# A change to a kernel

A Trainium2 kernel in Tile. Each change is traced through the code before it is run; then its result is given, and at the end why.

## The inputs

From the reference program:

~~~python
D_MODEL = 1024
BATCH = 1
SEQ = 1024
DEPTH = 1
PLE_DIM = 256
LRU_WIDTH = D_MODEL
LRU_BLOCKS = 8
LRU_BLOCK = LRU_WIDTH // LRU_BLOCKS
CONV_WIDTH = 4
LRU_C = 8.0
GLA_HEADS = 4
GLA_DK = D_MODEL // 2 // GLA_HEADS
GLA_DV = D_MODEL // GLA_HEADS
GLA_GATE_RANK = 16
GLA_TAU = 16.0
GLA_CHUNK = 64
PEER_HEADS = 8
PEER_KEYS = 128
PEER_EXPERTS = PEER_KEYS * PEER_KEYS
PEER_TOPK = 16
PEER_QDIM = 128
PEER_HALF = PEER_QDIM // 2
PEER_TOKEN_BLOCK = 128
DN_ALPHA = (2.0 * DEPTH) ** 0.25
DN_BETA = (8.0 * DEPTH) ** -0.25
LN_EPS = 1e-5
RMS_EPS = 1e-6
IN_SPLITS = (LRU_WIDTH, LRU_WIDTH, GLA_HEADS * GLA_DK, GLA_HEADS * GLA_DK,
             GLA_HEADS * GLA_DV, GLA_HEADS * GLA_DV, GLA_GATE_RANK, D_MODEL, D_MODEL)
IN_WIDTH = sum(IN_SPLITS)
kernel_name = "hawk_gla_peer_deepnorm_hybrid"
_first_inputs = setup_inputs
~~~

The reference program's inputs, by name, type and shape:

~~~text
x: float32 [1, 1024, 1024]
p: float32 [1, 1, 1024, 256]
w_in: float32 [1, 1024, 7184]
conv_w: float32 [1, 4, 1024]
conv_b: float32 [1, 1024]
lru_wr: float32 [1, 8, 128, 128]
lru_br: float32 [1, 8, 128]
lru_wi: float32 [1, 8, 128, 128]
lru_bi: float32 [1, 8, 128]
lru_lambda: float32 [1, 1024]
gla_wf2: float32 [1, 16, 512]
gla_bf: float32 [1, 512]
gla_norm_g: float32 [1, 1024]
w_out: float32 [1, 1024, 1024]
ln1_g: float32 [1, 1024]
ln1_b: float32 [1, 1024]
peer_wq: float32 [1, 1024, 1024]
peer_subkeys: float32 [1, 8, 2, 128, 64]
peer_u: float32 [1, 16384, 1024]
peer_v: float32 [1, 16384, 1024]
ple_gate_w: float32 [1, 1024, 1024]
ple_proj_w: float32 [1, 256, 1024]
ln2_g: float32 [1, 1024]
ln2_b: float32 [1, 1024]
~~~

## The kernel

This version passes the check below. Parts that the changes do not touch are left out, as marked.

~~~python
from contextlib import ExitStack
import concourse.bass as bass
import concourse.tile as tile
from concourse import mybir
from concourse.masks import make_identity
from concourse._compat import with_exitstack
F32 = mybir.dt.float32
F32R = mybir.dt.float32r
BF16 = mybir.dt.bfloat16
I32 = mybir.dt.int32
U32 = mybir.dt.uint32
AF = mybir.ActivationFunctionType
ALU = mybir.AluOpType
AX = mybir.AxisListType
PSUM = bass.MemoryType.PSUM
P = 128
T = 1024
D = 1024
KD = D // P
HT = 512
UT = 256
NH = T // HT
TT = HT // P
HEADS = 8
TOPK = 16
NSEL = HEADS * TOPK
KEYS = 128
ALPHA = 2.0 ** 0.25
LN_EPS = 1e-5
RMS_EPS = 1e-6
# ... lines 31 to 36 stand in the diff
    nc = tc.nc
# ... lines 38 to 54 stand in the diff
    g_d = dram.tile([KEYS // 8, P, HT // 16, 8, 16], F32, name="g_d")
    sc_d = dram.tile([T // P, P, HEADS, 2 * KEYS], F32, name="sc_d")
    def pz(name):
        return ps.tile([P, 512], F32, name=name, tag="pz", bufs=3)
    ident = const.tile([P, P], F32, name="ident")
    make_identity(nc, ident)
    ones = mconst.tile([P, 1], F32, name="ones")
    nc.vector.memset(ones, 1.0)
    zeros_bf = mconst.tile([P, P], BF16, name="zeros_bf")
    nc.vector.memset(zeros_bf, 0.0)
    def load(name, src, shape):
        t = mconst.tile(shape, F32, name=name)
        nc.sync.dma_start(t, src)
        return t
    conv_w = load("conv_w", a["conv_w"], [P, 8, 4])
    conv_b = load("conv_b", a["conv_b"], [P, 8])
# ... lines 71 to 73 left out
    gla_bf = load("gla_bf", a["gla_bf"], [P, 4])
    gla_g = load("gla_norm_g", a["gla_norm_g"], [P, 8])
    wf2 = load("gla_wf2", a["gla_wf2"], [16, 512])
    wfl = load("w_flow", a["w_flow"], [P, KD, 16])
    subk = load("subkeys", a["subkeys"], [P, HEADS, KEYS])
    nc.vector.tensor_scalar(gla_g, gla_g, 0.5, None, op0=ALU.mult)
    def row_bcast(t, src):
        nc.sync.dma_start(t, bass.AP(tensor=src.tensor, offset=src.offset, ap=[[0, P], [1, D]]))
# ... lines 82 to 88 stand in the diff
    j32i = mconst.tile([P, 1], I32, name="j32i")
    nc.vector.tensor_single_scalar(j32i, jcol, 31, op=ALU.bitwise_and)
    irow = mconst.tile([P, 32], I32, name="irow")
    nc.gpsimd.iota(irow, pattern=[[1, 32]], base=0, channel_multiplier=0)
    lmask = mconst.tile([P, 6, 32], F32, name="lmask")
    jsh = mconst.tile([P, 1], I32, name="jsh")
    ish = mconst.tile([P, 32], I32, name="ish")
    jf = mconst.tile([P, 1], F32, name="jf")
    i_f = mconst.tile([P, 32], F32, name="i_f")
    for n, s in enumerate((16, 8, 4, 2, 1)):
        sh = s.bit_length() - 1
        nc.vector.tensor_single_scalar(jsh, j32i, sh, op=ALU.logical_shift_right)
# ... lines 101 to 115 left out
    c4 = mconst.tile([P, 8], F32, name="c4")
# ... lines 117 to 120 left out
    nc.scalar.activation(e0, e0, AF.Exp, scale=-1.0)
    nc.vector.tensor_scalar(e1, e0, 2.0, None, op0=ALU.add)
    nc.vector.reciprocal(e1, e1)
    nc.vector.tensor_mul(e0, e0, e1)
    nc.vector.tensor_mul(e1, e0, e0)
    nc.vector.memset(e2, 1.0 / 17.0)
    for n in (15, 13, 11, 9, 7, 5, 3, 1):
        nc.vector.tensor_mul(e2, e2, e1)
        nc.vector.tensor_scalar(e2, e2, 1.0 / n, None, op0=ALU.add)
    nc.vector.scalar_tensor_tensor(e2, e2, 2.0, e0, op0=ALU.mult, op1=ALU.mult)
# ... lines 131 to 140 stand in the diff
    def mm3(o, wh, wl, xh, xl, first, last):
        nc.tensor.matmul(o, wh, xh, start=first, stop=False)
        nc.tensor.matmul(o, wh, xl, start=False, stop=False)
        nc.tensor.matmul(o, wl, xh, start=False, stop=last)
    def weights(src, name, shape):
        raw = wpool.tile(shape, F32, name=f"raw_{name}", tag="wraw")
        nc.sync.dma_start(raw, src)
        h = wpool.tile(shape, F32R, name=f"wh_{name}", tag="wh")
        l = wpool.tile(shape, F32R, name=f"wl_{name}", tag="wl")
        split(h, l, raw)
        return h, l
    def matT(src, X, name):
        wh, wl = weights(src, name, [P, KD, P])
# ... lines 154 to 160 stand in the diff
        kk = kd // n
        W = [weights(src[:, j * kk:(j + 1) * kk], name, [P, kk, 256]) for j in range(n)]
        for c in range(TT):
# ... lines 164 to 172 stand in the diff
    nc.vector.memset(h_last, 0.0)
    S = []
    for h in range(4):
        s_t = mconst.tile([P, 256], F32, name=f"S{h}")
        nc.vector.memset(s_t, 0.0)
        S.append(s_t)
    def lru_block(hf, n, X, m):
        zx = lru.tile([P, 3 + HT], F32, name="zx")
# ... lines 181 to 225 stand in the diff
        split(wh, wl, wfl)
        o = pz("pfl")
        for k in range(KD):
            mm3(o[:16], wh[:, k], wl[:, k], X[0][:, k], X[1][:, k], k == 0, k == KD - 1)
        fl = gla.tile([16, HT], F32, name="fl")
        nc.scalar.activation(fl, o[:16], AF.Copy)
        return fl
    def gla_head(hf, h, X, fl, m):
        o = pz("pf")
        nc.tensor.matmul(o, wf2[:, h * P:(h + 1) * P], fl, start=True, stop=True)
# ... lines 236 to 249 stand in the diff
        o = matT(a["w_z"][20 + h], X, "zk")
        k_ = gla.tile([P, HT], F32, name="k_")
        nc.scalar.activation(k_, o, AF.Copy)
# ... lines 253 to 266 stand in the diff
        pb = pz("pb")
        for c in range(TT):
            nc.tensor.matmul(pb[:, c * P:(c + 1) * P], rn[:, c:c + 1].to_broadcast([P, P]), ident, start=True, stop=True)
# ... lines 270 to 275 stand in the diff
            tr = gla.tile([P, HT], F32, name="tr")
            nc.scalar.activation(tr, o, AF.Tanh, scale=0.5)
            nc.vector.scalar_tensor_tensor(tr, tr, 1.0, o, op0=ALU.add, op1=ALU.mult)
            nc.vector.tensor_mul(oT[:, e], oT[:, e], tr)
            o = matT(a["w_z"][48 + n], X, "gb")
            tb = gla.tile([P, HT], F32, name="tb", tag="tr")
# ... lines 282 to 309 stand in the diff
            else:
                nc.vector.tensor_mul(Qv[:, :, 0, :], Qv[:, :, 0, :], Pv[:, :, 1, s - 1:s].to_broadcast([P, nb, s]))
            nc.vector.tensor_mul(Pv[:, :, 1, :], Pv[:, :, 1, :], Pv[:, :, 0, s - 1:s].to_broadcast([P, nb, s]))
# ... lines 313 to 323 stand in the diff
            nc.tensor.matmul(A[0:64, 64:128], ks[64][:, c, :], qs[64][:, c, :], start=False, stop=False,
                             skip_group_check=True)
            for b in range(2):
                nc.tensor.matmul(A[64 * b:64 * b + 32, 64 * b + 32:64 * b + 64], ks[32][:, 2 * c + b, :],
                                 qs[32][:, 2 * c + b, :], start=False, stop=b == 1, skip_group_check=True)
            for n, s in enumerate((16, 8, 4, 2, 1, 0)):
                kk = ks[s] if s else k_
                qq = qs[s] if s else q
                for b in range(4):
                    bs = slice(c * P + 32 * b, c * P + 32 * b + 32)
                    nc.tensor.matmul(B[32 * b:32 * b + 32, n, :], kk[:, bs], qq[:, bs], start=True, stop=True,
                                     skip_group_check=True)
            Bm = gla.tile([P, 6, 32], F32, name="Bm")
            nc.vector.tensor_mul(Bm, B, lmask)
            Dg = gla.tile([P, 32], F32, name="Dg")
            nc.vector.tensor_reduce(Dg, Bm.rearrange("p l i -> p i l"), axis=AX.X, op=ALU.add)
            AT = gla.tile([P, 4, 32], F32, name="AT", bufs=2)
# ... lines 341 to 363 stand in the diff
        return h, l
    def mixer(hf):
        X = act_split("x")
        for k in range(KD):
            raw = wpool.tile([P, HT], F32, name="xraw", tag="wraw")
            nc.sync.dma_start(raw, a["xT"][:, k, hf * HT:(hf + 1) * HT])
            split(X[0][:, k], X[1][:, k], raw)
# ... lines 371 to 379 stand in the diff
    def layer_norm(y, o, g, b, w):
        st = small.tile([P, 2, 6], F32, name=f"st{w}")
        for j in range(2):
            nc.vector.bn_stats(st[:, j], y[:, j * 512:(j + 1) * 512])
        mv = small.tile([P, 2], F32, name=f"mv{w}")
        nc.vector.bn_aggr(mv, st)
        rs = small.tile([P, 1], F32, name=f"rs{w}")
        nc.scalar.activation(rs, mv[:, 1:2], AF.Sqrt, bias=eps_l)
        nc.vector.reciprocal(rs, rs)
        nc.vector.tensor_scalar(o, y, mv[:, 0:1], rs, op0=ALU.subtract, op1=ALU.mult)
        nc.vector.tensor_mul(o, o, g)
        nc.vector.tensor_add(o, o, b)
    def post(hf, m):
        M = act_split("m")
        for k in range(KD):
            nc.scalar.activation(M[0][:, k], m[:, k], AF.Copy, scale=0.5)
            nc.vector.scalar_tensor_tensor(M[1][:, k], m[:, k], 0.5, M[0][:, k], op0=ALU.mult, op1=ALU.subtract)
        y = gla.tile([P, TT, D], F32, name="y", tag="m")
        for c in range(TT):
            t0 = hf * HT + c * P
            nc.sync.dma_start(y[:, c], a["x"][t0:t0 + P])
        for j in range(4):
# ... lines 402 to 408 stand in the diff
        for c in range(TT):
            layer_norm(y[:, c], y[:, c], ln1_g, ln1_b, 1)
            nc.sync.dma_start(x1_d[hf * TT + c], y[:, c])
            for k4 in range(2):
                o = pz("pt")
                for k in range(4):
                    kk = 4 * k4 + k
                    nc.tensor.transpose(o[:, k * P:(k + 1) * P], y[:, c, kk * P:(kk + 1) * P], ident)
                ov = o.rearrange("p (k t) -> p k t", k=4)
                split(X[0][:, 4 * k4:4 * k4 + 4, c * P:(c + 1) * P], X[1][:, 4 * k4:4 * k4 + 4, c * P:(c + 1) * P], ov)
        if tap:
            tap(f"x1_{hf}", y)
        for h in range(HEADS):
# ... lines 422 to 424 left out
            sc = gla.tile([P, TT, 256], F32, name="sc_st", tag="v")
            o = [pz(f"psc{hp}") for hp in range(2)]
            for c in range(TT):
                ts = slice(c * P, (c + 1) * P)
                for hp in range(2):
                    pp = slice(64 * hp, 64 * hp + 64)
                    nc.tensor.matmul(o[hp][:, ts], qh[pp, ts], subk[pp, h], start=True, stop=True)
            for hp in range(2):
                nc.scalar.activation(sc[:, :, hp * KEYS:(hp + 1) * KEYS], o[hp].rearrange("p (c k) -> p c k", c=TT), AF.Copy)
            for c in range(TT):
                nc.sync.dma_start(sc_d[hf * TT + c, :, h], sc[:, c])
        E = []
        for k in range(2):
# ... lines 438 to 528 stand in the diff
        for s in range(NSEL):
            ug = gath.tile([P, D], F32, name="ug", tag="rows")
# ... lines 531 to 562 stand in the diff
        bt = gath.tile([P, D], F32, name="bt", tag="rows")
        nc.sync.dma_start(bt, base_d[ti])
        for e in range(2):
            es = slice(e * 512, (e + 1) * 512)
            nc.vector.scalar_tensor_tensor(bt[:, es], bt[:, es], 0.5, ffn[:, es], op0=ALU.mult, op1=ALU.add)
        layer_norm(bt, bt, ln2_g, ln2_b, 2)
        nc.sync.dma_start(out[ti * P:(ti + 1) * P], bt)
    def dense_gates(R, g_p, hps):
        for tb in range(HT // 16):
            T3 = R[tb * 16 // P]
            gs = g_p.tile([P, KEYS, 16], F32, name="gst", tag="g")
            for q in range(4):
                o = hps.tile([P, 4, KEYS], F32, name="pg", tag="h")
                for r in range(4):
                    t = (tb * 16 + q * 4 + r) % P
                    oj = g_p.tile([P, P], F32, name="oj", bufs=4)
                    nc.vector.tensor_scalar(oj, iota128, T3[:, 1, t:t + 1], None, op0=ALU.is_equal)
                    oi = g_p.tile([P, P], F32, name="oi", bufs=4)
                    nc.vector.tensor_scalar(oi, iota128, T3[:, 0, t:t + 1], T3[:, 2, t:t + 1], op0=ALU.is_equal,
# ... lines 582 to 587 stand in the diff
        with ExitStack() as dctx:
            g_p = dctx.enter_context(tc.tile_pool(name="g_p", bufs=2))
            d_p = dctx.enter_context(tc.tile_pool(name="d_p", bufs=3))
            hps = dctx.enter_context(tc.tile_pool(name="hps", bufs=2, space=PSUM))
            vps = dctx.enter_context(tc.tile_pool(name="vps", bufs=4, space=PSUM))
            acc = [d_p.tile([P, D], F32, name=f"acc{c}", bufs=1) for c in range(TT)]
            dense_gates(R, g_p, hps)
# ... lines 595 to 602 left out
            def load_g(g):
                G = []
# ... lines 605 to 609 left out
            def hidden(g, i, G):
                o = hps.tile([P, HT], F32, name="ph", tag="h")
                for n in range(2):
                    uh, ul = split_d(a["uT"][8 * g + i, :, 4 * n:4 * n + 4], "u", [P, 4, P])
                    for k in range(4):
                        mm3(o, uh[:, k], ul[:, k], X[0][:, 4 * n + k], X[1][:, 4 * n + k], n + k == 0, n * k == 3)
                w = d_p.tile([P, HT], F32, name="w", bufs=2)
                nc.scalar.activation(w, o, AF.Gelu)
                for q in range(2):
                    wq = w[:, 256 * q:256 * q + 256].rearrange("p (b t) -> p b t", t=16)
                    nc.vector.tensor_mul(wq, wq, G[q][:, :, i])
# ... lines 621 to 626 stand in the diff
                o = [vps.tile([P, 512], F32, name=f"pv{c}", tag="v") for c in range(TT)]
                for i in range(8):
                    r = (8 * g + i) * P
                    vh, vl = split_d(a["peer_v"][r:r + P, es], "v", [P, 512])
# ... lines 631 to 636 stand in the diff
                    else:
                        nc.vector.tensor_add(acc[c][:, es], acc[c][:, es], o[c])
            G = load_g(0)
            W = [hidden(0, i, G) for i in range(8)]
            for g in range(NG):
                value(g, W, 0)
                Wn = []
                if g + 1 < NG:
                    G = load_g(g + 1)
                    Wn += [hidden(g + 1, i, G) for i in range(RING - 8)]
                value(g, W, 1)
# ... lines 648 to 664 stand in the diff
        return np.ascontiguousarray(x)
    def cols(w, n):
        k = w.shape[0] // P
        return c(w.reshape(k, P, n, w.shape[1] // n).transpose(2, 1, 0, 3))
    g = {n: np.asarray(v) for n, v in i.items()}
    w = g["w_in"][0]
    o = {}
    o["xT"] = c(g["x"][0].T.reshape(KD, P, T).transpose(1, 0, 2))
    o["x"] = c(g["x"][0])
    o["w_z"] = cols(np.concatenate([w[:, :5120], w[:, 5136:]], axis=1), 56)
    o["w_flow"] = c(w[:, 5120:5136].reshape(KD, P, 16).transpose(1, 0, 2))
    o["conv_w"] = c(g["conv_w"][0].reshape(4, 8, P).transpose(2, 1, 0))
    for n in ("conv_b", "lru_br", "lru_bi", "lru_lambda", "gla_norm_g"):
# ... lines 678 to 685 stand in the diff
    o["ple_proj_w"] = cols(g["ple_proj_w"][0], 4)
    o["peer_wq"] = cols(g["peer_wq"][0], 8)
    for n in ("ln1_g", "ln1_b", "ln2_g", "ln2_b"):
        o[n] = c(g[n][0])
    o["subkeys"] = c(g["peer_subkeys"][0].transpose(1, 3, 0, 2).reshape(P, HEADS, KEYS))
    o["pT"] = c(g["p"][0, 0].T.reshape(2, P, T).transpose(1, 0, 2))
    o["uT"] = c(g["peer_u"][0].reshape(KEYS, KEYS, KD, P).transpose(0, 3, 2, 1))
# ... lines 693 to 711 left out
~~~

## The check

Each version is built for the chip and then run in the instruction-level simulator with its race detector on. The run must end, and the outputs must be finite and agree with the reference within bounds. A version can fail by a data race, a semaphore race, a deadlock, NaN or inf, wrong values, a read of memory that it has not written, or a refusal by the build. The simulator fills memory that was never written with NaN and refuses most reads of bytes that still belong to an earlier tile. Tile gives a tile its slot at its first write; tiles of one tag take their slots in the order in which the code first writes them, while other ready work may be reordered; a deadlock over slots is found when the kernel is built. The race detector takes semaphore waits and drains, with what follows from them, as order. Queue order serves between TensorE's matmuls and transposes, except in the row-tile case below; on another engine it does not order a compute instruction's write after an earlier compute instruction's read, whatever the distance. It also counts as data races, when nothing orders them, two engines on one PSUM bank and 32-partition quadrant, reads included; two matmuls from different row tiles of one tiling mode into one bank and quadrant; and two Pool instructions in which different Q7 cores both read or both write the same 16 partitions, the cores being counted from each operand's start partition. A wait on an engine's compute instruction covers its earlier compute instructions. Most reads of SBUF or PSUM bytes last written under another tensor's name are refused, padding included.

## Change 1, to the kernel above

~~~diff
--- before.py
+++ after.py
@@ -31,6 +31,8 @@
 NEG = -3.0e38
 ROWS = 6
 RING = 10
+RATE = (0.75, 0.5, 0.65)
+ORDER = "GABGAGAGBGAGBGBGG"
 LEVELS = (1, 2, 4, 8, 16, 32, 64)
 @with_exitstack
 def kernel_body(ctx: ExitStack, tc: tile.TileContext, a: dict, out: bass.AP, tap=None):
@@ -38,17 +40,18 @@
     const = ctx.enter_context(tc.tile_pool(name="const", bufs=1))
     acts = ctx.enter_context(tc.tile_pool(name="acts", bufs=1))
     peer = ctx.enter_context(tc.tile_pool(name="peer", bufs=1))
-    keep = ctx.enter_context(tc.tile_pool(name="keep", bufs=4))
+    keep = ctx.enter_context(tc.tile_pool(name="keep", bufs=3))
+    rt = ctx.enter_context(tc.tile_pool(name="rt", bufs=1))
     small = ctx.enter_context(tc.tile_pool(name="small", bufs=2))
     gath = ctx.enter_context(tc.tile_pool(name="gath", bufs=ROWS))
     ps_f = ctx.enter_context(tc.tile_pool(name="ps_f", bufs=1, space=PSUM))
     dram = ctx.enter_context(tc.tile_pool(name="dram", bufs=1, space=bass.MemoryType.DRAM))
     mctx = ctx.enter_context(ExitStack())
+    lru = mctx.enter_context(tc.tile_pool(name="lru", bufs=2))
+    gla = mctx.enter_context(tc.tile_pool(name="gla", bufs=1))
+    wpool = mctx.enter_context(tc.tile_pool(name="wpool", bufs=2))
     mconst = mctx.enter_context(tc.tile_pool(name="mconst", bufs=1))
-    wpool = mctx.enter_context(tc.tile_pool(name="wpool", bufs=2))
-    lru = mctx.enter_context(tc.tile_pool(name="lru", bufs=1))
-    gla = mctx.enter_context(tc.tile_pool(name="gla", bufs=1))
-    rt = mctx.enter_context(tc.tile_pool(name="rt", bufs=1))
+    psg = mctx.enter_context(tc.tile_pool(name="psg", bufs=1, space=PSUM))
     ps = mctx.enter_context(tc.tile_pool(name="ps", bufs=1, space=PSUM))
     x1_d = dram.tile([T // P, P, D], F32, name="x1_d")
     base_d = dram.tile([T // P, P, D], F32, name="base_d")
@@ -82,7 +85,7 @@
         return t
     iota128 = const.tile([P, P], F32, name="iota128")
     nc.gpsimd.iota(iota128, pattern=[[1, P]], base=0, channel_multiplier=0, allow_small_or_imprecise_dtypes=True)
-    iota16 = mconst.tile([P, TOPK], F32, name="iota16")
+    iota16 = const.tile([P, TOPK], F32, name="iota16")
     nc.gpsimd.iota(iota16, pattern=[[1, TOPK]], base=0, channel_multiplier=0, allow_small_or_imprecise_dtypes=True)
     jcol = mconst.tile([P, 1], I32, name="jcol")
     nc.gpsimd.iota(jcol, pattern=[[0, 1]], base=0, channel_multiplier=1)
@@ -131,10 +134,36 @@
     nc.vector.tensor_scalar(c4, lam, -1.0, 0.0, op0=ALU.mult, op1=ALU.max)
     nc.vector.tensor_add(c4, c4, e2)
     nc.vector.tensor_scalar(c4, c4, 4.0, None, op0=ALU.mult)
+    nz = mconst.tile([P, 8], F32, name="nz")
+    nc.vector.tensor_scalar(nz, c4, -2.0, None, op0=ALU.mult)
+    half = mconst.tile([P, 1], F32, name="half")
+    nc.vector.memset(half, 0.5)
+    minus1 = mconst.tile([P, 1], F32, name="minus1")
+    nc.vector.memset(minus1, -1.0)
+    ngla_bf = mconst.tile([P, 4], F32, name="ngla_bf")
+    nc.vector.tensor_scalar(ngla_bf, gla_bf, -1.0, None, op0=ALU.mult)
+    QS, KS = {}, {}
+    for lv in (1, 2, 4, 8, 16):
+        QS[lv] = mconst.tile([P, UT], F32, name=f"qs{lv}")
+        nc.gpsimd.memset(QS[lv], 0.0)
+        if lv > 1:
+            KS[lv] = mconst.tile([P, UT], F32, name=f"ks{lv}")
+            nc.gpsimd.memset(KS[lv], 0.0)
     eps_r = mconst.tile([P, 1], F32, name="eps_r")
     nc.vector.memset(eps_r, RMS_EPS)
     eps_l = const.tile([P, 1], F32, name="eps_l")
     nc.vector.memset(eps_l, LN_EPS)
+    flow = {"it": None, "credit": 0.0, "rate": 0.0, "routing": False}
+    def pump(t):
+        if flow["it"] is None:
+            return
+        flow["credit"] += t * flow["rate"]
+        while flow["credit"] > 0:
+            try:
+                flow["credit"] -= next(flow["it"])
+            except StopIteration:
+                flow["it"] = None
+                return
     def split(h, l, src):
         nc.scalar.activation(h, src, AF.Copy)
         nc.vector.tensor_tensor(l, src, h, op=ALU.subtract)
@@ -154,7 +183,10 @@
         o = pz(f"p{name}")
         for k in range(KD):
             mm3(o, wh[:, k], wl[:, k], X[0][:, k], X[1][:, k], k == 0, k == KD - 1)
+        pump(5.2)
         return o
+    def rows(X):
+        return [[x[:, k] for k in range(KD)] for x in X]
     def mat(src, X, name, kd, done):
         o = [pz(f"p{name}{c}").rearrange("p (c e) -> p c e", c=2) for c in range(TT // 2)]
         n = max(kd // 4, 1)
@@ -164,9 +196,10 @@
             ts = slice(c * P, (c + 1) * P)
             for k in range(kd):
                 wh, wl = W[k // kk]
-                mm3(o[c // 2][:, c % 2], X[0][:, k, ts], X[1][:, k, ts], wh[:, k % kk], wl[:, k % kk],
+                mm3(o[c // 2][:, c % 2], X[0][k][:, ts], X[1][k][:, ts], wh[:, k % kk], wl[:, k % kk],
                     k == 0, k == kd - 1)
             done(c, o[c // 2][:, c % 2])
+            pump(0.33 * kd)
     conv_tail = mconst.tile([P, 8, 3], F32, name="conv_tail")
     nc.vector.memset(conv_tail, 0.0)
     h_last = mconst.tile([P, 8], F32, name="h_last")
@@ -181,45 +214,50 @@
         nc.vector.tensor_copy(zx[:, :3], conv_tail[:, n])
         o = matT(a["w_z"][n], X, "zx")
         nc.scalar.activation(zx[:, 3:], o, AF.Copy)
+        ua = lru.tile([P, HT], F32, name="ua")
+        nc.scalar.activation(ua, o, AF.Identity, bias=conv_b[:, n:n + 1], scale=conv_w[:, n, 3:4])
         if hf + 1 < NH:
             nc.vector.tensor_copy(conv_tail[:, n], zx[:, HT:HT + 3])
-        wr = lru.tile([P, P], F32, name="wr", bufs=2)
-        wi = lru.tile([P, P], F32, name="wi", bufs=2)
-        nc.sync.dma_start(wr, a["lru_wr"][n])
-        nc.sync.dma_start(wi, a["lru_wi"][n])
-        ua = lru.tile([P, HT], F32, name="ua")
-        nc.vector.tensor_scalar(ua, zx[:, 3:], conv_w[:, n, 3:4], conv_b[:, n:n + 1], op0=ALU.mult, op1=ALU.add)
+        wri = lru.tile([P, 2, P], F32, name="wri")
+        nc.sync.dma_start(wri, a["lru_wri"][n])
         for j in (2, 1, 0):
             nc.vector.scalar_tensor_tensor(ua, zx[:, j:j + HT], conv_w[:, n, j:j + 1], ua, op0=ALU.mult, op1=ALU.add)
+        yield
         pr = pz("pr")
-        nc.tensor.matmul(pr, wr, ua, start=True, stop=True)
+        nc.tensor.matmul(pr, wri[:, 0], ua, start=True, stop=True)
         pi = pz("pi")
-        nc.tensor.matmul(pi, wi, ua, start=True, stop=True)
+        nc.tensor.matmul(pi, wri[:, 1], ua, start=True, stop=True)
+        pump(1.7)
         r = lru.tile([P, HT], F32, name="r")
         nc.scalar.activation(r, pr, AF.Sigmoid, bias=lru_br[:, n:n + 1])
         iu = lru.tile([P, HT], F32, name="iu")
         nc.scalar.activation(iu, pi, AF.Sigmoid, bias=lru_bi[:, n:n + 1])
         nc.vector.tensor_mul(iu, iu, ua)
+        c0 = lru.tile([P, HT], F32, name="c0", tag="gy")
+        nc.scalar.activation(c0, r, AF.Exp, scale=nz[:, n:n + 1])
         nc.scalar.activation(r, r, AF.Tanh, scale=c4[:, n:n + 1])
+        nc.scalar.activation(c0, c0, AF.Identity, bias=half, scale=0.5)
         c = lru.tile([P, HT], F32, name="c")
-        nc.vector.tensor_scalar(c, r, 1.0, None, op0=ALU.add)
-        nc.vector.reciprocal(c, c)
+        nc.vector.scalar_tensor_tensor(c, r, 1.0, c0, op0=ALU.add, op1=ALU.mult)
+        nc.vector.scalar_tensor_tensor(c, c, 2.0, c0, op0=ALU.subtract, op1=ALU.mult)
         nc.scalar.activation(r, r, AF.Sqrt)
-        nc.vector.scalar_tensor_tensor(iu, iu, 2.0, c, op0=ALU.mult, op1=ALU.mult)
+        nc.vector.scalar_tensor_tensor(iu, iu, -2.0, c, op0=ALU.mult, op1=ALU.mult)
         nc.vector.tensor_mul(iu, iu, r)
-        nc.vector.tensor_scalar(c, c, 2.0, -1.0, op0=ALU.mult, op1=ALU.add)
-        h = lru.tile([P, HT], F32, name="h")
-        nc.vector.tensor_tensor_scan(h, c, iu, h_last[:, n:n + 1], op0=ALU.mult, op1=ALU.add)
+        nc.scalar.activation(c, c, AF.Identity, bias=minus1, scale=-2.0)
+        nc.vector.tensor_tensor_scan(iu, c, iu, h_last[:, n:n + 1], op0=ALU.mult, op1=ALU.add)
         if hf + 1 < NH:
-            nc.vector.tensor_copy(h_last[:, n:n + 1], h[:, HT - 1:HT])
+            nc.vector.tensor_copy(h_last[:, n:n + 1], iu[:, HT - 1:HT])
+        yield
         o = matT(a["w_z"][8 + n], X, "zy")
         gy = lru.tile([P, HT], F32, name="gy")
         nc.scalar.activation(gy, o, AF.Gelu)
-        nc.vector.tensor_mul(h, h, gy)
+        nc.vector.tensor_mul(iu, iu, gy)
+        yield
         o = matT(a["w_z"][40 + n], X, "ga")
         tg = lru.tile([P, HT], F32, name="tg", tag="gy")
         nc.scalar.activation(tg, o, AF.Tanh, scale=0.5)
-        nc.vector.scalar_tensor_tensor(m[:, n], tg, 1.0, h, op0=ALU.add, op1=ALU.mult)
+        nc.vector.scalar_tensor_tensor(m[:, n], tg, 1.0, iu, op0=ALU.add, op1=ALU.mult)
+        yield
     def gla_flow(X):
         wh = gla.tile([P, KD, 16], F32R, name="wfh")
         wl = gla.tile([P, KD, 16], F32R, name="wfl_")
@@ -236,14 +274,17 @@
         al = gla.tile([P, HT], F32, name="al")
         ab = gla.tile([P, HT], F32, name="ab")
         nc.scalar.activation(ab, o, AF.Abs, bias=gla_bf[:, h:h + 1])
-        nc.vector.tensor_scalar(al, o, gla_bf[:, h:h + 1], 0.0, op0=ALU.add, op1=ALU.min)
+        nc.scalar.activation(al, o, AF.Relu, bias=ngla_bf[:, h:h + 1], scale=-1.0)
         nc.scalar.activation(ab, ab, AF.Exp, scale=-1.0)
         nc.scalar.activation(ab, ab, AF.Ln, bias=1.0)
-        nc.vector.tensor_sub(al, al, ab)
-        nc.scalar.activation(al, al, AF.Tanh, scale=1.0 / 32.0)
-        nc.vector.tensor_scalar(al, al, -1.0, 1.0, op0=ALU.mult, op1=ALU.add)
-        nc.vector.reciprocal(al, al)
-        nc.vector.tensor_scalar(al, al, 2.0, -1.0, op0=ALU.mult, op1=ALU.add)
+        nc.vector.tensor_add(al, al, ab)
+        c0 = gla.tile([P, HT], F32, name="c0", tag="tr")
+        nc.scalar.activation(c0, al, AF.Exp, scale=-1.0 / 16.0)
+        nc.scalar.activation(al, al, AF.Tanh, scale=-1.0 / 32.0)
+        nc.scalar.activation(c0, c0, AF.Identity, bias=half, scale=0.5)
+        nc.vector.scalar_tensor_tensor(al, al, 1.0, c0, op0=ALU.subtract, op1=ALU.mult)
+        nc.vector.scalar_tensor_tensor(al, al, 2.0, c0, op0=ALU.add, op1=ALU.mult)
+        nc.scalar.activation(al, al, AF.Identity, bias=minus1, scale=2.0)
         o = matT(a["w_z"][16 + h], X, "zq")
         q_ = gla.tile([P, HT], F32, name="q_")
         nc.scalar.activation(q_, o, AF.Copy, scale=128.0 ** -0.5)
@@ -253,14 +294,21 @@
         v = gla.tile([P, TT, 256], F32, name="v")
         def v_done(c, o):
             nc.scalar.activation(v[:, c], o, AF.Copy)
-        mat(a["w_v"][h], X, "zv", KD, v_done)
+        mat(a["w_v"][h], rows(X), "zv", KD, v_done)
+        yield
         oT = gla.tile([P, 2, HT], F32, name="oT")
-        pn = pz("pn")
         for u in range(HT // UT):
-            gla_unit(hf, h, u, al[:, u * UT:(u + 1) * UT], q_[:, u * UT:(u + 1) * UT], k_[:, u * UT:(u + 1) * UT],
-                     v[:, u * UT // P:(u + 1) * UT // P], oT[:, :, u * UT:(u + 1) * UT], pn)
+            yield from gla_unit(hf, h, u, al[:, u * UT:(u + 1) * UT], q_[:, u * UT:(u + 1) * UT],
+                                k_[:, u * UT:(u + 1) * UT], v[:, u * UT // P:(u + 1) * UT // P],
+                                oT[:, :, u * UT:(u + 1) * UT])
         if tap and hf == 0:
             tap(f"oT{h}", oT)
+        sq = gla.tile([P, 2, HT], F32, name="sq", tag="v")
+        nc.scalar.activation(sq, oT, AF.Square)
+        pn = pz("pn")
+        for g in range(TT):
+            for e in range(2):
+                nc.tensor.matmul(pn[:, g:g + 1], sq[:, e, g * P:(g + 1) * P], ones, start=e == 0, stop=e == 1)
         rn = gla.tile([P, TT], F32, name="rn")
         nc.scalar.activation(rn, pn[:, :TT], AF.Sqrt, bias=eps_r, scale=1.0 / 256.0)
         nc.vector.reciprocal(rn, rn)
@@ -270,6 +318,7 @@
         for e in range(2):
             n = 2 * h + e
             nc.vector.scalar_tensor_tensor(oT[:, e], oT[:, e], gla_g[:, n:n + 1], pb, op0=ALU.mult, op1=ALU.mult)
+        yield
         for e in range(2):
             n = 2 * h + e
             o = matT(a["w_z"][32 + n], X, "gr")
@@ -282,28 +331,27 @@
             nc.scalar.activation(tb, o, AF.Tanh, scale=0.5)
             nc.vector.scalar_tensor_tensor(oT[:, e], tb, 1.0, oT[:, e], op0=ALU.add, op1=ALU.mult)
             nc.vector.tensor_add(m[:, n], m[:, n], oT[:, e])
-    def gla_unit(hf, h, u, Pd, q, k_, v, oT, pn):
+        yield
+    def gla_unit(hf, h, u, Pd, q, k_, v, oT):
         qs, ks = {}, {}
         Qd = gla.tile([P, UT], F32, name="Qd")
         for s in LEVELS:
             nb = UT // (2 * s)
             Pv = Pd.rearrange("p (n two s) -> p n two s", two=2, s=s)
             Qv = Qd.rearrange("p (n two s) -> p n two s", two=2, s=s)
+            qv = q.rearrange("p (n two s) -> p n two s", two=2, s=s)
+            kv = k_.rearrange("p (n two s) -> p n two s", two=2, s=s)
             if s <= 16:
-                qs[s] = gla.tile([P, UT], F32, name=f"qs{s}")
-                nc.vector.tensor_mul(qs[s], q, Pd)
-                if s == 1:
-                    ks[s] = k_
-                else:
-                    ks[s] = gla.tile([P, UT], F32, name=f"ks{s}")
-                    nc.vector.tensor_mul(ks[s], k_, Qd)
+                qs[s] = QS[s]
+                ks[s] = KS[s] if s > 1 else k_
+                qo = qs[s].rearrange("p (n two s) -> p n two s", two=2, s=s)[:, :, 1, :]
+                ko = ks[s].rearrange("p (n two s) -> p n two s", two=2, s=s)[:, :, 0, :]
             else:
-                qs[s] = gla.tile([P, nb, s], F32, name=f"qs{s}")
-                ks[s] = gla.tile([P, nb, s], F32, name=f"ks{s}")
-                qv = q.rearrange("p (n two s) -> p n two s", two=2, s=s)
-                kv = k_.rearrange("p (n two s) -> p n two s", two=2, s=s)
-                nc.vector.tensor_mul(qs[s], qv[:, :, 1, :], Pv[:, :, 1, :])
-                nc.vector.tensor_mul(ks[s], kv[:, :, 0, :], Qv[:, :, 0, :])
+                qo = qs[s] = gla.tile([P, nb, s], F32, name=f"qs{s}")
+                ko = ks[s] = gla.tile([P, nb, s], F32, name=f"ks{s}")
+            nc.vector.tensor_mul(qo, qv[:, :, 1, :], Pv[:, :, 1, :])
+            if s > 1:
+                nc.vector.tensor_mul(ko, kv[:, :, 0, :], Qv[:, :, 0, :])
             if s == 1:
                 nc.vector.tensor_copy(Qv[:, :, 0, :], Pv[:, :, 1, :])
                 nc.vector.memset(Qv[:, :, 1, :], 1.0)
@@ -313,11 +361,11 @@
         qP = gla.tile([P, UT], F32, name="qP")
         nc.vector.tensor_mul(qP, q, Pd)
         nc.vector.tensor_mul(Qd, k_, Qd)
-        sq = gla.tile([P, 2, UT], F32, name="sq", tag="ab")
+        yield
         for c in range(UT // P):
             cs = slice(c * P, (c + 1) * P)
             g = u * (UT // P) + c
-            pA = ps.tile([P, 320], F32, name="pA", tag="pA")
+            pA = psg.tile([P, 320], F32, name="pA")
             A = pA[:, :P]
             B = pA[:, P:].rearrange("p (l i) -> p l i", i=32)
             nc.tensor.matmul(A, zeros_bf, zeros_bf, start=True, stop=False, skip_group_check=True)
@@ -341,23 +389,22 @@
             nc.vector.tensor_tensor(AT, Dg[:, None, :].to_broadcast([P, 4, 32]),
                                     bmask[:, :, None].to_broadcast([P, 4, 32]), op=ALU.mult)
             nc.vector.tensor_add(AT, AT, A.rearrange("p (b i) -> p b i", b=4))
-            po = ps.tile([P, 2, P], F32, name="po", tag="po")
+            po = psg.tile([P, 2, P], F32, name="po")
             for e in range(2):
                 es = slice(e * P, (e + 1) * P)
                 nc.tensor.matmul(po[:, e], S[h][:, es], qP[:, cs], start=True, stop=False)
                 nc.tensor.matmul(po[:, e], v[:, c, es], AT, start=False, stop=True)
             nc.scalar.activation(oT[:, :, cs], po, AF.Copy)
-            nc.scalar.activation(sq[:, :, cs], po, AF.Square)
-            for e in range(2):
-                nc.tensor.matmul(pn[:, g:g + 1], sq[:, e, cs], ones, start=e == 0, stop=e == 1, skip_group_check=True)
             if hf + 1 < NH or g + 1 < TT:
-                pk = ps.tile([P, 384], F32, name="pk", tag="pk")
+                pk = psg.tile([P, 384], F32, name="pk")
                 nc.tensor.transpose(pk[:, :P], Qd[:, cs], ident)
                 kT = gla.tile([P, P], F32, name="kT", bufs=2)
                 nc.scalar.activation(kT, pk[:, :P], AF.Copy)
                 nc.tensor.matmul(pk[:, P:], kT, v[:, c, :], start=True, stop=True)
                 nc.vector.scalar_tensor_tensor(S[h], S[h], Pd[:, (c + 1) * P - 1:(c + 1) * P], pk[:, P:],
                                                op0=ALU.mult, op1=ALU.add)
+            pump(2.5)
+            yield
     def act_split(name):
         h = acts.tile([P, KD, HT], F32R, name=f"{name}h", tag="acth")
         l = acts.tile([P, KD, HT], F32R, name=f"{name}l", tag="actl")
@@ -371,9 +418,13 @@
         m = gla.tile([P, KD, HT], F32, name="m")
         fl = gla_flow(X)
         for h in range(4):
-            lru_block(hf, 2 * h, X, m)
-            lru_block(hf, 2 * h + 1, X, m)
-            gla_head(hf, h, X, fl, m)
+            A = lru_block(hf, 2 * h, X, m)
+            B = lru_block(hf, 2 * h + 1, X, m)
+            G = gla_head(hf, h, X, fl, m)
+            for x in ORDER:
+                next({"A": A, "B": B, "G": G}[x])
+            for x in (A, B, G):
+                assert next(x, None) is None
         if tap:
             tap(f"m{hf}", m)
         return m
@@ -402,7 +453,7 @@
             js = slice(j * 256, (j + 1) * 256)
             def mix_done(c, o):
                 nc.vector.scalar_tensor_tensor(y[:, c, js], y[:, c, js], ALPHA, o, op0=ALU.mult, op1=ALU.add)
-            mat(a["w_out"][j], M, "mix", KD, mix_done)
+            mat(a["w_out"][j], rows(M), "mix", KD, mix_done)
         X = act_split("x1")
         ln1_g = row_bcast(gla.tile([P, D], F32, name="ln1_g", tag="v"), a["ln1_g"])
         ln1_b = row_bcast(gla.tile([P, D], F32, name="ln1_b", tag="oT"), a["ln1_b"])
@@ -438,91 +489,127 @@
             raw = wpool.tile([P, HT], F32, name="eraw", tag="wraw")
             nc.sync.dma_start(raw, a["pT"][:, k, hf * HT:(hf + 1) * HT])
             E.append(raw)
-        Eh = lru.tile([P, 2, HT], F32R, name="Eh", tag="h")
-        El = lru.tile([P, 2, HT], F32R, name="El", tag="c")
+        Eh = [gla.tile([P, HT], F32R, name=f"Eh{k}", tag=t) for k, t in ((0, "al"), (1, "ab"))]
+        El = [gla.tile([P, HT], F32R, name=f"El{k}", tag=t) for k, t in ((0, "q_"), (1, "k_"))]
         for k in range(2):
-            split(Eh[:, k], El[:, k], E[k])
+            split(Eh[k], El[k], E[k])
+        R = []
         for j in range(4):
             js = slice(j * 256, (j + 1) * 256)
+            if hf:
+                while flow["routing"]:
+                    next(flow["it"])
+                drain(route(hf * TT + j, True, R))
             tg = gla.tile([P, TT, 256], F32, name="tge", tag="oT")
             def gate_done(c, o):
                 nc.scalar.activation(tg[:, c], o, AF.Tanh, scale=0.5)
-            mat(a["ple_gate_w"][j], X, "plg", KD, gate_done)
+            mat(a["ple_gate_w"][j], rows(X), "plg", KD, gate_done)
             def proj_done(c, o):
                 nc.vector.scalar_tensor_tensor(tg[:, c], tg[:, c], 1.0, o, op0=ALU.add, op1=ALU.mult)
                 nc.vector.scalar_tensor_tensor(tg[:, c], y[:, c, js], 2.0 * ALPHA, tg[:, c], op0=ALU.mult, op1=ALU.add)
                 nc.sync.dma_start(base_d[hf * TT + c, :, js], tg[:, c])
             mat(a["ple_proj_w"][j], (Eh, El), "plp", 2, proj_done)
-        return X
+        return X, R
+    def drain(it):
+        for _ in it:
+            pass
     HG = 4
-    def route(ti, dense):
-        gate = keep.tile([P, NSEL], F32, name="gate")
-        keys = rt.tile([P, 2, NSEL], F32, name="keys")
+    def route(ti, dense, R):
+        flow["routing"] = True
+        gate = rt.tile([P, NSEL], F32, name="gate_d", tag="w") if dense else keep.tile([P, NSEL], F32, name="gate")
+        v16 = rt.tile([P, 2 * HEADS, TOPK], F32, name="v16")
+        i16 = rt.tile([P, 2 * HEADS, TOPK], U32, name="i16")
         for g in range(HEADS // HG):
             sc = rt.tile([P, 2 * HG, KEYS], F32, name="sc")
             nc.sync.dma_start(sc, sc_d[ti, :, g * HG:(g + 1) * HG].rearrange("p h (two k) -> p (h two) k", two=2))
-            v16 = rt.tile([P, 2 * HG, TOPK], F32, name="v16")
-            i16 = rt.tile([P, 2 * HG, TOPK], U32, name="i16")
-            for n in range(2 * HG):
-                nc.vector.max(v16[:, n, 0:8], sc[:, n])
-                nc.vector.max_index(i16[:, n, 0:8], v16[:, n, 0:8], sc[:, n])
-                nc.vector.match_replace(sc[:, n], v16[:, n, 0:8], sc[:, n], NEG)
-                nc.vector.max(v16[:, n, 8:16], sc[:, n])
-                nc.vector.max_index(i16[:, n, 8:16], v16[:, n, 8:16], sc[:, n])
-            i16f = rt.tile([P, 2 * HG, TOPK], F32, name="i16f")
-            nc.vector.tensor_copy(i16f, i16)
-            v2 = v16.rearrange("p (h two) k -> p h two k", two=2)
-            i2 = i16f.rearrange("p (h two) k -> p h two k", two=2)
-            cand = rt.tile([P, HG, TOPK, TOPK], F32, name="cand", tag="sc")
-            bs = rt.tile([P, HG, TOPK], F32, name="bs")
-            bp = rt.tile([P, HG, TOPK], U32, name="bp")
-            B4 = [P, HG, TOPK, TOPK]
-            nc.vector.tensor_tensor(cand, v2[:, :, 0, :, None].to_broadcast(B4),
-                                    v2[:, :, 1, None, :].to_broadcast(B4), op=ALU.add)
-            for h in range(HG):
-                cf = cand[:, h].rearrange("p i j -> p (i j)")
-                nc.vector.max(bs[:, h, 0:8], cf)
-                nc.vector.max_index(bp[:, h, 0:8], bs[:, h, 0:8], cf)
-                nc.vector.match_replace(cf, bs[:, h, 0:8], cf, NEG)
-                nc.vector.max(bs[:, h, 8:16], cf)
-                nc.vector.max_index(bp[:, h, 8:16], bs[:, h, 8:16], cf)
-            rk = rt.tile([P, 2, HG, TOPK], U32, name="rk")
-            nc.vector.tensor_single_scalar(rk[:, 0], bp, 4, op=ALU.logical_shift_right)
-            nc.vector.tensor_single_scalar(rk[:, 1], bp, 15, op=ALU.bitwise_and)
-            gs = slice(g * HG * TOPK, (g + 1) * HG * TOPK)
-            rkf = rt.tile([P, 2, HG, TOPK], F32, name="rkf")
-            nc.vector.tensor_copy(rkf, rk)
+            for m in range(2 * HG):
+                n = 2 * HG * g + m
+                nc.vector.max(v16[:, n, 0:8], sc[:, m])
+                nc.vector.max_index(i16[:, n, 0:8], v16[:, n, 0:8], sc[:, m])
+                nc.vector.match_replace(sc[:, m], v16[:, n, 0:8], sc[:, m], NEG)
+                nc.vector.max(v16[:, n, 8:16], sc[:, m])
+                nc.vector.max_index(i16[:, n, 8:16], v16[:, n, 8:16], sc[:, m])
+                yield 1.0
+        i16f = rt.tile([P, 2 * HEADS, TOPK], F32, name="i16f")
+        nc.vector.tensor_copy(i16f, i16)
+        v2 = v16.rearrange("p (h two) k -> p h two k", two=2)
+        i2 = i16f.rearrange("p (h two) k -> p h two k", two=2)
+        cand = rt.tile([P, HEADS, 80], F32, name="cand", tag="sc")
+        nc.vector.tensor_tensor(cand[:, :, 0:16], v2[:, :, 1, :], v2[:, :, 0, 0:1].to_broadcast([P, HEADS, 16]), op=ALU.add)
+        nc.vector.tensor_tensor(cand[:, :, 16:72].rearrange("p h (i j) -> p h i j", j=8),
+                                v2[:, :, 0, 1:8, None].to_broadcast([P, HEADS, 7, 8]),
+                                v2[:, :, 1, None, 0:8].to_broadcast([P, HEADS, 7, 8]), op=ALU.add)
+        nc.vector.tensor_tensor(cand[:, :, 72:80], v2[:, :, 0, 8:16], v2[:, :, 1, 0:1].to_broadcast([P, HEADS, 8]), op=ALU.add)
+        yield 1.0
+        bs = rt.tile([P, HEADS, TOPK], F32, name="bs")
+        bp = rt.tile([P, HEADS, TOPK], U32, name="bp")
+        for h in range(HEADS):
+            cf = cand[:, h]
+            nc.vector.max(bs[:, h, 0:8], cf)
+            nc.vector.max_index(bp[:, h, 0:8], bs[:, h, 0:8], cf)
+            nc.vector.match_replace(cf, bs[:, h, 0:8], cf, NEG)
+            nc.vector.max(bs[:, h, 8:16], cf)
+            nc.vector.max_index(bp[:, h, 8:16], bs[:, h, 8:16], cf)
+            yield 0.7
+        rk = rt.tile([P, 2, NSEL], U32, name="rk")
+        bpf = bp.rearrange("p h k -> p (h k)")
+        nc.vector.tensor_single_scalar(rk[:, 0], bpf, 3, op=ALU.logical_shift_right)
+        nc.vector.tensor_single_scalar(rk[:, 1], bpf, 7, op=ALU.bitwise_and)
+        rkf = rt.tile([P, 2, NSEL], F32, name="rkf")
+        nc.vector.tensor_copy(rkf, rk)
+        w = rt.tile([P, NSEL], F32, name="w", tag="w2")
+        e8 = rt.tile([P, NSEL], F32, name="e8")
+        nc.vector.tensor_copy(w, bpf)
+        nc.vector.tensor_scalar(w, w, -72.0, 0.0, op0=ALU.add, op1=ALU.max)
+        nc.vector.tensor_scalar(e8, rkf[:, 0], 1.0, 8.0, op0=ALU.is_equal, op1=ALU.mult)
+        nc.vector.tensor_add(rkf[:, 1], rkf[:, 1], e8)
+        nc.vector.tensor_sub(rkf[:, 1], rkf[:, 1], w)
+        nc.vector.tensor_scalar(rkf[:, 0], rkf[:, 0], -1.0, 0.0, op0=ALU.add, op1=ALU.max)
+        nc.vector.tensor_add(rkf[:, 0], rkf[:, 0], w)
+        yield 1.5
+        keys = rt.tile([P, 2, NSEL], F32, name="keys", tag="rk")
+        B4 = [P, HG, TOPK, TOPK]
+        for g in range(HEADS // HG):
+            hs = slice(g * HG, (g + 1) * HG)
             for p in range(2):
-                nc.vector.tensor_tensor(cand, rkf[:, p, :, :, None].to_broadcast(B4),
+                rv = rkf[:, p].rearrange("p (h k) -> p h k", k=TOPK)[:, hs]
+                eq = rt.tile(B4, F32, name="eq", tag="sc")
+                nc.vector.tensor_tensor(eq, rv[:, :, :, None].to_broadcast(B4),
                                         iota16[:, None, None, :].to_broadcast(B4), op=ALU.is_equal)
-                nc.vector.tensor_tensor(cand, cand, i2[:, :, p, None, :].to_broadcast(B4), op=ALU.mult)
-                nc.vector.tensor_reduce(keys[:, p, gs].rearrange("p (h k) -> p h k", h=HG), cand, axis=AX.X, op=ALU.add)
-            gv = gate[:, gs].rearrange("p (h k) -> p h k", h=HG)
-            nc.vector.tensor_tensor(gv, bs, bs[:, :, 0:1].to_broadcast([P, HG, TOPK]), op=ALU.subtract)
-            nc.scalar.activation(gv, gv, AF.Exp)
-            sm = rt.tile([P, HG], F32, name="sm")
-            nc.vector.tensor_reduce(sm, gv, axis=AX.X, op=ALU.add)
-            nc.vector.reciprocal(sm, sm)
-            nc.vector.tensor_tensor(gv, gv, sm[:, :, None].to_broadcast([P, HG, TOPK]), op=ALU.mult)
-        o = pz("pidx")
+                nc.vector.tensor_tensor(eq, eq, i2[:, hs, p, None, :].to_broadcast(B4), op=ALU.mult)
+                nc.vector.tensor_reduce(keys[:, p].rearrange("p (h k) -> p h k", k=TOPK)[:, hs], eq, axis=AX.X, op=ALU.add)
+                yield 3.4
+        gv = gate.rearrange("p (h k) -> p h k", h=HEADS)
+        nc.vector.tensor_tensor(gv, bs, bs[:, :, 0:1].to_broadcast([P, HEADS, TOPK]), op=ALU.subtract)
+        nc.scalar.activation(gv, gv, AF.Exp)
+        sm = rt.tile([P, HEADS], F32, name="sm")
+        nc.vector.tensor_reduce(sm, gv, axis=AX.X, op=ALU.add)
+        nc.vector.reciprocal(sm, sm)
+        nc.vector.tensor_tensor(gv, gv, sm[:, :, None].to_broadcast([P, HEADS, TOPK]), op=ALU.mult)
         if dense:
+            o = pz("pidx")
             T3 = acts.tile([P, 3, P], F32, name="T3", bufs=TT)
             for n, x in enumerate((keys[:, 0], keys[:, 1], gate)):
                 nc.tensor.transpose(o[:, n * P:(n + 1) * P], x, ident)
             nc.scalar.activation(T3, o[:, :3 * P].rearrange("p (n t) -> p n t", n=3), AF.Copy)
-            return T3
-        idf = rt.tile([P, NSEL], F32, name="idf")
+            R.append(T3)
+            flow["routing"] = False
+            return
+        idf = rt.tile([P, NSEL], F32, name="idf", tag="e8")
         nc.vector.scalar_tensor_tensor(idf, keys[:, 0], float(KEYS), keys[:, 1], op0=ALU.mult, op1=ALU.add)
         idx = keep.tile([P, NSEL], I32, name="idx")
         nc.vector.tensor_copy(idx, idf)
+        o = ps_f.tile([P, D], F32, name="pidx", tag="ffn")
         nc.tensor.transpose(o[:, :P], idf, ident)
         idxT = keep.tile([P, P], I32, name="idxT")
         nc.vector.tensor_copy(idxT, o[:, :P])
         if tap:
             tap(f"idx{ti}", idx)
             tap(f"gate{ti}", gate)
-        return idx, idxT, gate
-    def gather_tile(ti, idx, idxT, gate):
+        R.append((idx, idxT, gate))
+        flow["routing"] = False
+        yield 1.0
+    def gather_u(ti, idx, idxT, gate, H):
         x1 = peer.tile([P, D], F32, name="x1g")
         nc.sync.dma_start(x1, x1_d[ti])
         hid = small.tile([P, NSEL], F32, name="hid")
@@ -531,32 +618,60 @@
             nc.gpsimd.indirect_dma_start(out=ug, out_offset=None, in_=a["peer_u"],
                                          in_offset=bass.IndirectOffsetOnAxis(ap=idx[:, s:s + 1], axis=0))
             nc.vector.scalar_tensor_tensor(ug, ug, 1.0, x1, op0=ALU.mult, op1=ALU.mult, accum_out=hid[:, s:s + 1])
+            yield 1.46
         if tap:
             tap(f"hid{ti}", hid)
         nc.scalar.activation(hid, hid, AF.Gelu)
         nc.vector.tensor_mul(hid, hid, gate)
+        H.append(hid)
+    def gather_v(ti, idx, idxT, gate, H):
         ffn = ps_f.tile([P, D], F32, name="ffn")
-        nc.tensor.transpose(ffn[:, :P], hid, ident)
+        nc.tensor.transpose(ffn[:, :P], H[0], ident)
         pw = small.tile([P, P], F32, name="pw")
         nc.scalar.activation(pw, ffn[:, :P], AF.Copy)
-        R = 8
-        for ph in range(32 // R):
-            w32 = peer.tile([P, 4, R, 32], F32, name="w32")
-            nc.gpsimd.memset(w32, 0.0)
+        N = 4
+        for ph in range(32 // N):
+            w32 = peer.tile([P, 4, N, 32], F32, name="w32", bufs=2)
+            nc.vector.memset(w32, 0.0)
             for c in range(4):
-                dst = w32[:, c].rearrange("p r e -> p (r e)")[:, ph * R:ph * R + (R - 1) * 33 + 1:33]
-                nc.vector.tensor_copy(dst, pw[:, 32 * c + ph * R:32 * c + ph * R + R])
-            for r in range(R):
+                dst = w32[:, c].rearrange("p r e -> p (r e)")[:, ph * N:ph * N + (N - 1) * 33 + 1:33]
+                nc.vector.tensor_copy(dst, pw[:, 32 * c + ph * N:32 * c + ph * N + N])
+            for r in range(N):
                 for c in range(4):
-                    t = 32 * c + ph * R + r
+                    t = 32 * c + ph * N + r
                     vg = gath.tile([P, D], F32, name="vg", tag="rows")
                     nc.gpsimd.indirect_dma_start(out=vg, out_offset=None, in_=a["peer_v"],
                                                  in_offset=bass.IndirectOffsetOnAxis(ap=idxT[:, t:t + 1], axis=0))
                     for e in range(2):
                         nc.tensor.matmul(ffn[32 * c:32 * c + 32, e * 512:(e + 1) * 512], w32[:, c, r],
                                          vg[:, e * 512:(e + 1) * 512], start=ph == 0 and r == 0,
-                                         stop=ph == 32 // R - 1 and r == R - 1, skip_group_check=True)
+                                         stop=ph == 32 // N - 1 and r == N - 1, skip_group_check=True)
+                    yield 1.46
         finish(ti, ffn)
+    def weave(*its):
+        its = list(its)
+        while its:
+            for it in list(its):
+                x = next(it, None)
+                if x is None:
+                    its.remove(it)
+                else:
+                    yield x
+    def chain(*its):
+        for it in its:
+            yield from it
+    def gathers(n):
+        R, H = [], [[] for _ in range(n)]
+        yield from route(0, False, R)
+        for c in range(n + 1):
+            its = []
+            if c < n:
+                its.append(gather_u(c, *R[c], H[c]))
+            if c + 1 < n:
+                its.append(route(c + 1, False, R))
+            if c > 0:
+                its.append(gather_v(c - 1, *R[c - 1], H[c - 1]))
+            yield from weave(*its)
     def finish(ti, ffn):
         ln2_g = row_bcast(gath.tile([P, D], F32, name="ln2_g", tag="rows"), a["ln2_g"])
         ln2_b = row_bcast(gath.tile([P, D], F32, name="ln2_b", tag="rows"), a["ln2_b"])
@@ -582,6 +697,7 @@
                                             op1=ALU.mult)
                     nc.tensor.matmul(o[:, r], oj, oi, start=True, stop=True)
                 nc.scalar.activation(gs[:, :, 4 * q:4 * q + 4].rearrange("p i t -> p t i"), o, AF.Copy)
+                pump(0.9)
             nc.sync.dma_start(g_d[:, :, tb].rearrange("g j i t -> j g (i t)"),
                               gs.rearrange("p (g i) t -> p g (i t)", i=8))
     def dense(X, R):
@@ -621,6 +737,7 @@
                 wh = d_p.tile([P, HT], F32R, name="wdh", bufs=RING)
                 wl = d_p.tile([P, HT], F32R, name="wdl", bufs=RING)
                 split(wh, wl, w)
+                pump(5.2)
                 return wh, wl
             def value(g, W, e):
                 es = slice(e * 512, (e + 1) * 512)
@@ -631,6 +748,7 @@
                     for c in range(TT):
                         ts = slice(c * P, (c + 1) * P)
                         mm3(o[c], W[i][0][:, ts], W[i][1][:, ts], vh, vl, i == 0, i == 7)
+                    pump(2.6)
                 for c in range(TT):
                     if g == 0:
                         nc.vector.tensor_copy(acc[c][:, es], o[c])
@@ -648,17 +766,21 @@
                 if g + 1 < NG:
                     Wn += [hidden(g + 1, i, G) for i in range(RING - 8, 8)]
                 W = Wn
+            if flow["it"] is not None:
+                drain(flow["it"])
             for c in range(TT):
                 finish(TT + c, acc[c])
     m = mixer(0)
     post(0, m)
-    R = [route(c, False) for c in range(TT)]
-    for c in range(TT):
-        gather_tile(c, *R[c])
+    flow["it"] = gathers(TT)
+    for _ in range(24):
+        next(flow["it"])
+    flow["rate"] = RATE[0]
     m = mixer(1)
-    X = post(1, m)
-    R = [route(TT + c, True) for c in range(TT)]
+    flow["rate"] = RATE[1]
+    X, R = post(1, m)
     mctx.close()
+    flow["rate"] = RATE[2]
     dense(X, R)
 def layouts(np, i):
     def c(x):
@@ -678,8 +800,7 @@
         o[n] = c(g[n][0].reshape(8, P).T)
     o["gla_bf"] = c(g["gla_bf"][0].reshape(4, P).T)
     o["gla_wf2"] = c(g["gla_wf2"][0])
-    o["lru_wr"] = c(g["lru_wr"][0])
-    o["lru_wi"] = c(g["lru_wi"][0])
+    o["lru_wri"] = c(np.stack([g["lru_wr"][0], g["lru_wi"][0]], axis=2))
     o["w_v"] = cols(w[:, 3072:4096], 4)
     o["w_out"] = cols(g["w_out"][0], 4)
     o["ple_gate_w"] = cols(g["ple_gate_w"][0], 4)
~~~

### Trace

1. The hunks, in order.
 - Constants `RATE` and `ORDER`.
 - Pools: `keep` 4→3 buffers, `rt` moved out of `mctx`, `lru` at 2 buffers, new PSUM pool `psg`.
 - `iota16` moves to `const`.
 - New `nz`, `half`, `minus1`, `ngla_bf`, `QS`, `KS`, `flow`, `pump`.
 - `matT`/`mat` call `pump`; operands of `mat` become lists.
 - `lru_block`, `gla_head`, `gla_unit` become generators; reciprocals become one Newton step; `sq` goes to tag `v`; `pn` is computed late.
 - `mixer` follows `ORDER`.
 - `post`: `Eh`/`El` take gla tags, dense routes run inside the loop.
 - `route`: 80 candidates, new rt tags, non-dense `pidx` in `ps_f` tag `ffn`.
 - Gathers split into `gather_u`/`gather_v`, woven; `w32` halves and doubles its buffers.
 - The dense phase pumps and drains; `lru_wri` replaces two inputs.

2. PSUM. `ps_f` holds [P,1024] F32 = 2 banks, `psg` holds pA, po, pk = 3, `ps` holds pz×3. The total is 8. After `mctx.close()`: 2 + hps 2 + vps 4 = 8. It fits.

3. SBUF, bytes per partition, from printed shapes.
 - acts 16384·2+1536·4 = 38912.
 - peer 4096+2048·2 = 8192.
 - keep 512·9 = 4608.
 - rt: sc 4096, v16, i16, i16f, rk, rkf 5120, bs, bp, w, w2, e8 2560, sm 32 = 11808.
 - small about 2300; gath 24576; const about 1100.
 - lru (2060+1024+2048·5)·2 = 26648.
 - wpool 4096·6 = 24576.
 - gla about 44950 (m 16384, v and oT 8192, six 2048 tiles, the rest small).
 - mconst about 22040, of which QS/KS 9216, S 4096, subk 4096, wf2 2048.
 
 The sum is about 209700 against roughly 208 KiB = 212992. About 3.2 KiB remain. Lines 101-115 and 422-424 are left out; a new 2 KiB tag there would still fit, padding is small. The margin is thin but positive. The dense pools replace about 118 KB of this and have about 121 KB.

4. Does `ORDER` match the yields? It has 17 letters: A at 1, 4, 6, 10; B at 2, 8, 12, 14; G nine times. `lru_block` yields 4 times. `gla_head` yields after `mat` (1), in two units of 1+2 (6), after the `pb` loop (1), at the end (1) = 9. The closing `assert next(x, None) is None` holds. `m[:, n]` is written by A's 4th step at 10 and B's at 14; `nc.vector.tensor_add(m[:, n], ...)` is in the last G at 16. First write precedes the add.

5. Lifetimes in `lru`. A and B together hold two zx, two ua, two iu; each tag has 2 slots. `c0`, `gy`, `tg` share tag `gy`, and each dies inside its own step. `conv_tail` is read into `zx[:, :3]` before its update. The scan writes `iu` over its own input at the same addresses, with `h_last` as initial; no shifted overlap arises.

6. LRU arithmetic. With a = exp(-2·c4·r), tanh(c4·r) = (1-a)/(1+a), so 1/(1+t) = (1+a)/2 = `c0`. Then c = (1+t)c0 and c = (c-2)c0 = -1/(1+t). `iu·(-2)·c` and `-2c-1` reproduce the old values. `c0` reads `r` before Tanh overwrites it.

7. GLA gate. Relu(-o-b) is -min(o+b,0); adding `ab` gives -logsigmoid. T = tanh(-al/32), and 1/(1-T) = (1+a)/2 with a = exp(-al/16). (T-1)c0, then (+2)c0, is the Newton step; `scale=2.0, bias=minus1` gives the decay. The signs agree.

8. `QS`/`KS`. Who writes the halves never written now? `nc.gpsimd.memset(QS[lv], 0.0)` and its KS twin do, once. Each level writes only half 1 of qs and half 0 of ks, always the same positions, which is the half `lmask` keeps. For s=1, ks is `k_`, fully written. Reuse between heads is a tracked dependency on one tile.

9. `sq` in tag `v`: all reads of v are in the chunk loops, earlier in code. `pn[:, g:g+1]` opens and closes each group (e=0, e=1) before the next, so a later start flag clears only finished groups. Only columns :TT are read.

10. `Eh`/`El` use tags al, ab, q_, k_, idle at that point in `post`; they are [P,512] F32R as needed. `X[0][k][:, ts]` works on lists and on `rows(X)`. For kd=2, n=1 and kk=2.

11. Candidates. A pair (i,j) of sorted lists in the top 16 needs (i+1)(j+1) ≤ 16. Row 0 has 16 columns, rows 1..7 have 8, rows 8..15 have 1. Index 15: `>>3` = 1, rank0 = max(0,0) = 0, rank1 = 7+8 = 15. Index 16: 2→1, rank1 0. Index 71: 8→7, 7. Index 79: 9→8, w = 7, rank0 15, rank1 7-7 = 0. All are right, and the order stays lexicographic, so ties keep their order. `keys` in tag `rk` comes after `rkf` has read rk; `eq` in tag `sc` after the last read of cand.

12. Mixed routes: can a dense route overlap another in code? `while flow["routing"]: next(flow["it"])` finishes an open one; the dense one is drained without a pump. No pz is used by the pumped generator, so nothing pumped touches `mctx` pools after close; `iota16`, `ident`, `eps_l` are in `const`.

13. Does `pidx` in tag `ffn` (one slot) deadlock? In weave c=1, `gather_v(0)` writes ffn in the first round; `route(2)` reaches `o = ps_f.tile(...)` after about 31 steps, while `gather_v(0)` has 128. The transpose waits for `finish(0)`, later in code. Does anything there need pidx? The remaining matmuls need w32, vg and idxT(0); `gather_u(1)` needs idx(1). Neither needs idxT(2). Other ready work may pass the waiting transpose, so no cycle forms. From weave c=1 on the ffn order is v0, pidx2, v1, pidx3, v2, v3, each released by work free of the next.

14. The same wait through `post(1)`: a dense route's `e8` slot may wait for idf(2), so for `finish(0)`; later pz tiles then wait by tag order. `finish(0)` needs base_d[0], rows slots, and `gather_u(1)` for rows order, which needs x1_d[1] and idx(1). The writes of `post(1)` go to base_d[4..7], x1_d[4..7]. No edge returns.

15. Other rotations. keep with 3: c-1, c, c+1 live, and idxT(3) takes idxT(0)'s slot after v(0). `hid` with 2: u(2) and hid(1). rows with 6: `finish` holds three. `w32`: slice end 28+99+1 = 128 fits 4·32; r·33+ph·4 hits column 4ph+r of row r. Start is set once per quadrant and bank, with the transpose's read ordered before.

16. `np.stack(..., axis=2)` on [8,128,128] gives [8,128,2,128], matching `wri` [P,2,P].

17. Weighing: no fault is found. The riskiest new access is the pidx transpose into the single `ffn` slot in mid-gather; it closes because the rest of `gather_v` reads only `idxT` of its own tile, written a weave earlier. The residual risks are that slot wait and the SBUF margin of about 3 KiB. The forecast is a pass.

Verdict before the run: it passes the check (chance of passing: 75 in 100).

### Result

The version passed the check.

## Why change 1 passed

A near version deadlocked:

~~~text
DeadlockException: Deadlock detected!
Tile v16_11365 (needed by I-11369, InstMax from kernel.py::524) is waiting for a slot of tag 'v16' (without tag= or offset=, a tile's tag is its name) of pool 'rt' (bufs=1); all of that tag's slots are held by v16_10003.
Tile wh_plp_11682 (needed by I-11684, InstActivation from kernel.py::168) is waiting for a slot of tag 'wh' of pool 'wpool' (bufs=2); all of that tag's slots are held by wh_plg_11547, wh_plg_11553.
Tile raw_plg_11927 (needed by I-11928, InstDMACopy from kernel.py::176) is waiting for a slot of tag 'wraw' of pool 'wpool' (bufs=2); all of that tag's slots are held by raw_plg_11921, raw_plp_11680.
[cut]
~~~

From that version to this one:

~~~diff
--- before.py
+++ after.py
@@ -154,5 +154,5 @@
     eps_l = const.tile([P, 1], F32, name="eps_l")
     nc.vector.memset(eps_l, LN_EPS)
-    flow = {"it": None, "credit": 0.0, "rate": 0.0}
+    flow = {"it": None, "credit": 0.0, "rate": 0.0, "routing": False}
     def pump(t):
         if flow["it"] is None:
@@ -498,4 +498,6 @@
             js = slice(j * 256, (j + 1) * 256)
             if hf:
+                while flow["routing"]:
+                    next(flow["it"])
                 drain(route(hf * TT + j, True, R))
             tg = gla.tile([P, TT, 256], F32, name="tge", tag="oT")
@@ -514,4 +516,5 @@
     HG = 4
     def route(ti, dense, R):
+        flow["routing"] = True
         gate = rt.tile([P, NSEL], F32, name="gate_d", tag="w") if dense else keep.tile([P, NSEL], F32, name="gate")
         v16 = rt.tile([P, 2 * HEADS, TOPK], F32, name="v16")
@@ -591,4 +594,5 @@
             nc.scalar.activation(T3, o[:, :3 * P].rearrange("p (n t) -> p n t", n=3), AF.Copy)
             R.append(T3)
+            flow["routing"] = False
             return
         idf = rt.tile([P, NSEL], F32, name="idf", tag="e8")
@@ -604,4 +608,5 @@
             tap(f"gate{ti}", gate)
         R.append((idx, idxT, gate))
+        flow["routing"] = False
         yield 1.0
     def gather_u(ti, idx, idxT, gate, H):
~~~

Most easily broken: a half-issued non-dense `route` when `post(1)` starts a dense one. Both use `rt`, `bufs=1`. Tile writes tiles of one tag first in code order. If the pumped route stops after writing `v16`, its remaining instructions come later in code than the dense route's. The dense `v16` needs the old one released; the old one's last reads are in that remainder and write `cand` in tag `sc`, whose first write, like those of the later tiles (`bs`, `rk`, `eq`), queues behind the dense tiles of those tags. Neither can go first.

Here `route` sets `flow["routing"] = True` on entry and clears it at its end, and `while flow["routing"]: next(flow["it"])` issues the remainder before `drain(route(hf * TT + j, True, R))`. The near version lacked only this. Its message names `v16_11365` waiting with the slot held by `v16_10003`. Which tag closed the cycle is likely one of those above. The `wh` and `wraw` lines show `wpool` tiles stuck as well, likely downstream. The rule is slot order, from the task's statement and the code; the message confirms the wait.

On a chip. No chip run of this version is shown, and a pass in the simulator leaves that open.

The trace in hindsight. The forecast was right. Step 12 decided it: it asked about an open route and quoted the loop that closes it, but never said that the alternative is a slot cycle in `rt`. Step 17 then ranked the `pidx` wait as riskiest.

Step 17 is false in "written a weave earlier": `route(k)` runs in weave k-1 and `gather_v(k)` in weave k+1, two apart; `route(0)` precedes weave 0.

Step 3 (space) and step 8 (which half `lmask` keeps) rested partly on left-out lines, and step 10 called tags idle across lines 422-424. The pass settles that the pools fit, though not by how much, and that the `ffn` and `e8` slot waits of steps 13 and 14 close.

To carry over. When a generator is pumped between other code and shares single-buffer tags with a routine called directly, check that it cannot be suspended holding one tag's slot while the last reads that release it depend on a first write, still due, in another tag that the direct call also takes.
